# A change to a kernel

A Trainium2 kernel in Tile. Each change is traced through the code before it is run; then its result is given, and at the end why.

## The inputs

From the reference program:

~~~python
D_MODEL = 1024
BATCH = 1
SEQ = 256
DEPTH = 1
CONV_DIM = D_MODEL
CONV_WIDTH = 31
GMLP_DIM = D_MODEL
GMLP_HEADS = 8
GMLP_HEAD_DIM = GMLP_DIM // GMLP_HEADS
CHUNK = 128
N_EXPERTS = 32
TOP_K = 4
D_EXPERT = D_MODEL
SWIGLU_ALPHA = 1.702
SWIGLU_LIMIT = 7.0
MOE_BLOCK = 256
LN_EPS = 1e-5
DEEPNORM_ALPHA = (2.0 * DEPTH) ** 0.25
DEEPNORM_BETA = (8.0 * DEPTH) ** -0.25
N_MOD = 6
IN_WIDTHS = (CONV_DIM, CONV_DIM, GMLP_DIM, GMLP_DIM, D_MODEL, D_MODEL)
IN_DIM = sum(IN_WIDTHS)
IN_SPLITS = tuple(int(s) for s in np.cumsum(IN_WIDTHS)[:-1])
kernel_name = "conformer_gmlp_moe_deepnorm_block"
_first_inputs = setup_inputs
_narrow_inputs = setup_inputs
~~~

The reference program's inputs, by name, type and shape:

~~~text
x: float32 [1, 256, 1024]
c: float32 [1, 1024]
w_ada: float32 [1, 1024, 6144]
b_ada: float32 [1, 6144]
w_in: float32 [1, 1024, 6144]
b_in: float32 [1, 6144]
conv_w: float32 [1, 31, 1024]
conv_b: float32 [1, 1024]
ln_a_g: float32 [1, 1024]
ln_a_b: float32 [1, 1024]
w_pa: float32 [1, 1024, 1024]
b_pa: float32 [1, 1024]
ln_v_g: float32 [1, 1024]
ln_v_b: float32 [1, 1024]
w_s: float32 [1, 8, 128, 128]
b_s: float32 [1, 8, 128]
w_pb: float32 [1, 1024, 1024]
b_pb: float32 [1, 1024]
w_out: float32 [1, 1024, 1024]
b_out: float32 [1, 1024]
post1_g: float32 [1, 1024]
post1_b: float32 [1, 1024]
w_router: float32 [1, 1024, 32]
b_router: float32 [1, 32]
w_up: float32 [1, 32, 1024, 2048]
b_up: float32 [1, 32, 2048]
w_down: float32 [1, 32, 1024, 1024]
b_down: float32 [1, 32, 1024]
post2_g: float32 [1, 1024]
post2_b: float32 [1, 1024]
~~~

## The kernel

This version passes the check below. Parts that the changes do not touch are left out, as marked.

~~~python
from contextlib import ExitStack
import concourse.bass as bass
import concourse.tile as tile
from concourse import mybir
from concourse._compat import with_exitstack
F32 = mybir.dt.float32
F32R = mybir.dt.float32r
BF16 = mybir.dt.bfloat16
I32 = mybir.dt.int32
U32 = mybir.dt.uint32
AF = mybir.ActivationFunctionType
ALU = mybir.AluOpType
AX = mybir.AxisListType
ET = mybir.EngineType
PSUM = bass.MemoryType.PSUM
P = 128
D = 1024
T = 256
KC = D // P
NE = 32
# ... lines 21 to 26 left out
NRAW = 4
# ... lines 28 to 33 left out
def tile_decoder_block(ctx: ExitStack, tc: tile.TileContext,
                       x, c, w_ada, b_ada, w_in, b_in, conv_w, conv_b, ln_a_g, ln_a_b, w_pa, b_pa,
                       ln_v_g, ln_v_b, w_s, b_s, w_pb, b_pb, w_out, b_out, post1_g, post1_b,
                       w_router, b_router, w_up, b_up, w_down, b_down, post2_g, post2_b, out):
    nc = tc.nc
    V, S, G, PE = nc.vector, nc.scalar, nc.gpsimd, nc.tensor
    cst = ctx.enter_context(tc.tile_pool(name="cst", bufs=1))
    wp = ctx.enter_context(tc.tile_pool(name="wp", bufs=UNITS))
# ... lines 42 to 46 left out
    ctx.enter_context(tc.manual_schedule(engines={ET.PE, ET.SP}))
    in_order = tc.manual_schedule(engines={ET.Activation, ET.DVE, ET.Pool})
    in_order.__enter__()
    def dbg(name, ap):
        if DBG is not None:
            DBG(nc, name, ap)
    def unit(name, dtype=F32):
        return wp.tile([P, 2048], dtype, tag="w", name=name)
    def unit_kt(name, dtype=F32):
        return unit(name, dtype).rearrange("p (k t) -> p k t", k=KC)
    def unit_jd(name, dtype=F32):
        return unit(name, dtype).rearrange("p (j d) -> p j d", j=2)
    def kt(t):
        return t.rearrange("p (k t) -> p k t", k=KC)
    def jd(t):
        return t.rearrange("p (j d) -> p j d", j=2)
    def hilo(name):
        return [unit_kt(name + "h", F32R), unit_kt(name + "l", F32R)]
    def ztile(name):
        return psz.tile([P, 512], F32, tag="z", name=name)
    def ttile(name):
        return pst.tile([P, 512], F32, tag="t", name=name)
    def ytile(name):
        return psy.tile([P, 512], F32, tag="y", name=name)
    xt = unit_jd("xt")
    U_a, U_b = unit("U_a"), unit("U_b")
    U_c, U_d, U_e, U_f = unit("U_c"), unit("U_d"), unit("U_e"), unit("U_f")
    acc = unit_kt("acc")
    raws = [unit_kt(f"raw{i}") for i in range(NRAW)]
    hls = [hilo(f"hl{i}") for i in range(2)]
    hT = cT = hilo("hT")
    gT = mT = hilo("gT")
    xn, sgA, h2 = jd(U_a), kt(U_a), jd(U_a)
    sgB, h2T = kt(U_b), kt(U_b)
# ... lines 81 to 87 stand in the diff
    start_raws = (raws + [acc] + [kt(u) for u in (U_b, U_c, U_d, U_e)])[:8]
    def raw_of(i):
        return start_raws[i] if i < 8 else raws[i % NRAW]
    released = set()
    def fetch():
        while taken[1] < len(plan):
            i = taken[1]
            last = i - NRAW if i >= 8 + NRAW else i % NRAW if i > 7 else None
            if last is not None and last not in released:
                return
            w, col0 = plan[i]
            nc.sync.dma_start(raw_of(i), w[0].rearrange("(k p) n -> p k n", p=P)[:, :, col0:col0 + T])
            taken[1] += 1
    def take(w, col0):
        i = taken[0]
        assert i < taken[1] and plan[i][1] == col0 and plan[i][0].tensor.name == w.tensor.name, (i, col0)
        taken[0] += 1
        return i
    def release(i):
        released.add(i)
        fetch()
    rows = pp1.tile([P, 4, P], F32, name="rows")
    V.memset(rows, 0.0)
# ... lines 111 to 113 left out
    crow = pp1.tile([KC, P], F32, name="crow")
# ... lines 115 to 126 left out
    def bcast_row(src, name):
        t = pp1.tile([P, D], F32, tag="bc", name=name, bufs=3)
        nc.sync.dma_start(t, src.to_broadcast([P, D]))
        return t
    zp = pp1.tile([P, KC * (T + TAPS - 1)], F32, name="zp")
    ws_raw = zp[:, :D].rearrange("p (h s) -> p h s", h=8)
    zpv = zp.rearrange("p (k t) -> p k t", k=KC)
    yo = [zp[:, i * 512:(i + 1) * 512] for i in range(2)]
    rsw = zp[:, 1024:1024 + T]
    gate1 = pp1.tile([P, D], F32, name="gate1")
    ident = cst.tile([P, P], F32, name="ident")
    G.memset(ident, 0.0)
    G.affine_select(out=ident, in_=ident, compare_op=ALU.not_equal, fill=1.0, base=0,
                    pattern=[[-1, P]], channel_multiplier=1)
# ... lines 141 to 146 left out
    G.iota(iota, pattern=[[1, P]], base=0, channel_multiplier=0, allow_small_or_imprecise_dtypes=True)
    iotap = cst.tile([P, 1], F32, name="iotap")
    G.iota(iotap, pattern=[[0, 1]], base=0, channel_multiplier=1, allow_small_or_imprecise_dtypes=True)
    iotaq = cst.tile([P, 4], F32, name="iotaq")
    G.iota(iotaq, pattern=[[-1, 4]], base=0, channel_multiplier=1, allow_small_or_imprecise_dtypes=True)
    fg, bg, pg, late = [], [], [], []
    def run_late():
        while late:
            late.pop(0)()
    def work(n, p=0):
        for i in range(n):
            for q in (fg, bg, fg, pg):
                if q:
                    q.pop(0)()
        for _ in range(min(4 if p < 48 else 0, len(fg))):
            fg.pop(0)()
    def rsqrt_ops(y, v, t, scale=1.0):
        yi = y.bitcast(I32)
        ops = [lambda: V.tensor_scalar(v, v, scale, EPS, op0=ALU.mult, op1=ALU.add),
               lambda: V.tensor_scalar(yi, v.bitcast(I32), 1, None, op0=ALU.logical_shift_right),
               lambda: V.tensor_scalar(yi, yi, -1, 0x5F3759DF, op0=ALU.mult, op1=ALU.add)]
        for _ in range(3):
            if v.shape[-1] == 1:
                ops += [lambda: V.scalar_tensor_tensor(t, y, v, y, op0=ALU.mult, op1=ALU.mult)]
            else:
                ops += [lambda: V.tensor_tensor(t, y, y, ALU.mult), lambda: V.tensor_tensor(t, t, v, ALU.mult)]
            ops += [lambda: V.tensor_scalar(t, t, -0.5, 1.5, op0=ALU.mult, op1=ALU.add),
                    lambda: V.tensor_tensor(y, y, t, ALU.mult)]
# ... lines 175 to 181 left out
    def affine_ops(dst, src, g, b, name):
        ops, mu, rs = ln_ops(src, name)
        return ops + [lambda: V.scalar_tensor_tensor(dst, src, mu, g, op0=ALU.subtract, op1=ALU.mult),
                      lambda: V.scalar_tensor_tensor(dst, dst, rs, b, op0=ALU.mult, op1=ALU.add)]
# ... lines 186 to 197 left out
    def split_into(dst, k, full):
        S.activation(dst[0][:, k, :], full, AF.Copy)
        late.append(lambda: V.tensor_tensor(dst[1][:, k, :], full, dst[0][:, k, :], ALU.subtract))
    pr = cst.tile([P, 4, P], F32, name="pr")
    cond = cst.tile([P, KC], F32, name="cond")
    modc = cst.tile([P, 16], F32, name="modc")
    def mod_rows(h):
        unit_no = take(w_ada, h * T)
        w = raw_of(unit_no)
        ps = ytile(f"psmod{h}")
        for kk in range(2):
            for g in range(4):
                k = g * 2 + kk
                PE.matmul(ps[g * 32:(g + 1) * 32, :T], cond[:, k:k + 1].to_broadcast([P, 32]),
# ... lines 212 to 214 left out
        return r, lambda: S.activation(r, ps[:, :T], AF.Copy)
    def mod_col(h, r):
        tp = ttile(f"tpmod{h}")
        for q in range(2):
            PE.matmul(tp[:, q:q + 1], r[:, q * P:(q + 1) * P], gsel, start=True, stop=True)
        V.scalar_tensor_tensor(modc[:, h * 2:(h + 1) * 2], tp[:, 0:2], 1.0 if h >= 4 else 0.0,
# ... lines 221 to 230 left out
    def split_upto(n):
        while nsplit[0] <= min(n, len(parts) - 1):
# ... lines 233 to 240 left out
            S.activation(hl[0][:, :, cs], raw[:, :, cs], AF.Copy)
# ... lines 242 to 249 left out
    def mm3(ps, a, b):
        for k in range(KC):
            PE.matmul(ps, a[0][k], b[0][k], start=k == 0, stop=False)
            PE.matmul(ps, a[0][k], b[1][k], start=False, stop=False)
        for k in range(KC):
            PE.matmul(ps, a[1][k], b[0][k], start=False, stop=k == KC - 1)
    def ksl(a, lo, hi):
        return [a[:, k, lo:hi] for k in range(KC)]
# ... lines 258 to 276 left out
    def run_steps(steps):
        after = None
        for i, (p, f) in enumerate(steps):
            if p is not None:
# ... lines 281 to 283 left out
            ev = f()
            if after:
                after()
            after = ev
            if p is not None:
# ... lines 289 to 293 left out
    def conv_tap(w, k):
        i = w * KC + k
        return pr[:, 1 + i // 124, i % 124:i % 124 + 1]
    def tap(k, w):
        if w == 0:
            V.tensor_scalar(acc[:, k, :], zpv[:, k, 0:T], conv_tap(0, k), pr[:, 0, 48 + k:49 + k],
                            op0=ALU.mult, op1=ALU.add)
        else:
            V.scalar_tensor_tensor(acc[:, k, :], zpv[:, k, w:w + T], conv_tap(w, k), acc[:, k, :],
                                   op0=ALU.mult, op1=ALU.add)
    def pool_tap(k, w):
        if w == 0:
            S.activation(acc[:, k, :], zpv[:, k, 0:T], AF.Identity, scale=conv_tap(0, k), bias=pr[:, 0, 48 + k:49 + k])
        else:
            t = pp1.tile([P, T], F32, tag="ptap", name=f"pt{k}_{w}", bufs=3)
            S.activation(t, zpv[:, k, w:w + T], AF.Copy, scale=conv_tap(w, k))
            G.tensor_tensor(acc[:, k, :], acc[:, k, :], t, ALU.add)
    def emit_gate(ch, ps):
        S.activation(sg[:, ch, :], ps, AF.Sigmoid, bias=pr[:, 0, 8 + ch:9 + ch])
    def emit_val(ch, ps):
        V.scalar_tensor_tensor(zpv[:, ch, TAPS - 1:], ps, pr[:, 0, ch:ch + 1], sg[:, ch, :],
                               op0=ALU.add, op1=ALU.mult)
# ... lines 316 to 320 left out
    def emit_v(j, u, ps):
        V.tensor_tensor(vt[:, j, u * T:(u + 1) * T], ps, row_bc["bv"][:, u * T:(u + 1) * T], ALU.add)
        late.append(lambda: S.activation(vt[:, j, u * T:(u + 1) * T], vt[:, j, u * T:(u + 1) * T], AF.Gelu))
    def emit_u(ch, ps):
        S.activation(uT[:, ch, :], ps, AF.Gelu, bias=pr[:, 0, 16 + ch:17 + ch])
# ... lines 326 to 330 left out
        G.affine_select(out=ws_raw, in_=ws_raw, compare_op=ALU.is_ge, fill=0.0, base=0,
                        pattern=[[0, 8], [-1, P]], channel_multiplier=1)
    def ws_T(hh):
        tp = ttile(f"tpws{hh}")
        for q in range(4):
            transpose(tp[:, q * P:(q + 1) * P], ws_raw[:, hh * 4 + q, :])
        return lambda: S.activation(wT[:, hh * 4:(hh + 1) * 4, :], tp.rearrange("p (h t) -> p h t", h=4), AF.Copy)
    def mix(h):
        tp = ttile(f"tpmix{h}")
        for j in range(2):
            PE.matmul(tp[:, j * P:(j + 1) * P], vt[:, j, h * P:(h + 1) * P], wT[:, h, :], start=True, stop=True)
        def ev():
            gf = pp1.tile([P, T], F32, tag="chk", name=f"gf{h}", bufs=2)
            V.tensor_tensor(gf.rearrange("p (j t) -> p j t", j=2), tp[:, :T].rearrange("p (j t) -> p j t", j=2),
                            bs[:, h:h + 1, :].to_broadcast([P, 2, P]), ALU.add)
            V.tensor_tensor(gf, gf, uT[:, h, :], ALU.mult)
            split_into(gT, h, gf)
        return ev
    mods = [(dst[:, q * T:(q + 1) * T], 8 + i * 4 + q)
            for i, dst in enumerate((gate1, shift2, scale2, gate2)) for q in range(4)]
    pend = []
    def mod_a():
        dst, h = mods.pop(0)
        r, ev = mod_rows(h)
        pend.append((dst, h, r))
        return ev
    def mod_b():
        dst, h, r = pend.pop(0)
        ps = ytile(f"psbc{h}")
        PE.matmul(ps[:, :T], gsel.to_broadcast([P, P]), r, start=True, stop=False)
        for q in range(2):
            row = h * 2 + q
            PE.matmul(ps[:, q * P:(q + 1) * P], ident[:, row:row + 1].to_broadcast([P, P]), rows[:, 3, :],
                      start=False, stop=q == 1)
        return lambda: S.activation(dst, ps[:, :T], AF.Copy)
    def emit_sig(dst, col):
        return lambda ch, ps: S.activation(dst[:, ch, :], ps, AF.Sigmoid, bias=pr[:, 0, col + ch:col + ch + 1])
    def emit_pb(ch, ps):
        V.scalar_tensor_tensor(sgB[:, ch, :], ps, pr[:, 0, 80 + ch:81 + ch], sgB[:, ch, :], op0=ALU.add, op1=ALU.mult)
    def emit_pa(ch, ps):
        V.scalar_tensor_tensor(sgA[:, ch, :], ps, pr[:, 0, 72 + ch:73 + ch], sgA[:, ch, :], op0=ALU.add, op1=ALU.mult)
# ... lines 372 to 374 left out
    wr = cst.tile([P, KC, NE], F32, name="wr")
# ... lines 376 to 383 left out
    def loads_v():
        nc.sync.dma_start(br, b_router.to_broadcast([P, NE]))
        row_bc.update(bv=bcast_row(b_in[:, 3 * D:4 * D], "bv"), lvg=bcast_row(ln_v_g, "lvg"),
                      lvb=bcast_row(ln_v_b, "lvb"))
        nc.sync.dma_start(bs.rearrange("p h t -> p (h t)"), b_s.rearrange("o h t -> o (h t)").to_broadcast([P, D]))
# ... lines 389 to 391 left out
    def first_expert():
        V.tensor_scalar(tri, iota, iotap, None, op0=ALU.is_gt)
# ... lines 394 to 402 left out
        V.tensor_scalar(kbase[:, 0:1], gf0, iotap, 65536.0, op0=ALU.is_equal, op1=ALU.mult)
        V.tensor_tensor(kbase[:, 0:1], kbase[:, 0:1], iotap, ALU.subtract)
    ag = dense_cm(w_in, D, hT, emit_gate, "ag")
    av = dense_cm(w_in, 0, hT, emit_val, "av")
    vv = dense_tm(w_in, 3 * D, hT, emit_v, "v")
    uu = dense_cm(w_in, 2 * D, hT, emit_u, "u")
    gb = dense_cm(w_in, 5 * D, hT, emit_sig(sgB, 40), "gb")
    ga = dense_cm(w_in, 4 * D, hT, emit_sig(sgA, 32), "ga")
# ... lines 411 to 425 left out
    def chan_sum(src, name):
        ps = ytile(name)
# ... lines 428 to 431 left out
        return csum, lambda: S.activation(csum, ps[:, :T], AF.Copy, scale=-1.0 / D if src is acc else 1.0 / D)
    def to_rows(col, name):
        ps = ytile(name)
        for j in range(2):
            PE.matmul(ps[:, j * P:(j + 1) * P], col[:, j:j + 1].to_broadcast([P, P]), ident, start=True, stop=True)
# ... lines 437 to 441 left out
    def conv_mean1():
        sums["mean"], ev = chan_sum(acc, "psmu")
        return ev
    def conv_mean2():
        ps = ytile("psmub")
        PE.matmul(ps[:, :T], gsel.to_broadcast([P, P]), sums["mean"], start=True, stop=True)
        def ev():
            for k in range(KC):
                V.tensor_tensor(acc[:, k, :], acc[:, k, :], ps[:, :T], ALU.add)
                S.activation(sq[:, k, :], acc[:, k, :], AF.Square)
        return ev
    def conv_var0():
        sums["var"], ev = chan_sum(sq, "psvar")
        return ev
    def conv_var1():
        ps = ytile("psvarc")
        for j in range(2):
            PE.matmul(ps[:, j:j + 1], sums["var"][:, j * P:(j + 1) * P], gsel, start=True, stop=True)
        def ev():
            V.tensor_copy(cm[:, :, 0], ps[:, 0:2])
            run(rsqrt_ops(cm[:, :, 1], cm[:, :, 0], cm[:, :, 2]))
        return ev
    def conv_var2():
        ps = to_rows(cm[:, :, 1], "psvarb")
        def ev():
            S.activation(rsw, ps, AF.Copy)
            for k in range(KC):
                fg.append(lambda k=k: conv_a(k))
                if k:
                    fg.append(lambda k=k - 1: conv_b_(k))
            fg.append(lambda: conv_b_(KC - 1))
        return ev
    def conv_a(k):
        V.scalar_tensor_tensor(acc[:, k, :], acc[:, k, :], pr[:, 0, 56 + k:57 + k], rsw, op0=ALU.mult, op1=ALU.mult)
        S.activation(sq[:, k, :], acc[:, k, :], AF.Sigmoid, bias=pr[:, 0, 64 + k:65 + k])
    def conv_b_(k):
        V.scalar_tensor_tensor(acc[:, k, :], acc[:, k, :], pr[:, 0, 64 + k:65 + k], sq[:, k, :],
                               op0=ALU.add, op1=ALU.mult)
        split_into(cT, k, acc[:, k, :])
    def pre_pa():
        flush()
        bout = row_bc["bout"]
        V.tensor_tensor(bout, bout, gate1, ALU.mult)
        for j in range(2):
            fg.append(lambda j=j: V.scalar_tensor_tensor(xt[:, j, :], xt[:, j, :], ALPHA, bout,
                                                         op0=ALU.mult, op1=ALU.add))
# ... lines 488 to 496 left out
    def wo_step(j, n, u):
        if u == 0:
            wops[n] = ztile(f"wop{j}{n}")
        ps = wops[n]
        mm3(ps[:, u * T:(u + 1) * T], [ksl(a, j * P, (j + 1) * P) for a in mT],
            [ksl(a, 0, T) for a in hl_of(wo[n * 4 + u * 2])])
        def ev():
            cols = slice(n * 512, (n + 1) * 512)
            V.tensor_tensor(yo[n], ps, gate1[:, cols], ALU.mult)
            V.tensor_tensor(xt[:, j, cols], yo[n], xt[:, j, cols], ALU.add)
            if n == 0:
                wops["ln"] = affine_ops(xt[:, j, :], xt[:, j, :], row_bc["p1g"], row_bc["p1b"], f"lnp{j}")
            wops["ln"].pop(0)()
            if n:
                fg.extend(wops["ln"] + affine_ops(h2[:, j, :], xt[:, j, :], scale2, shift2, f"ln2{j}"))
        return ev if u else None
# ... lines 513 to 515 left out
    def lookahead(seq, i):
        lim = [q for q, _ in seq[i:] if q is not None][:3]
        return max(seq[i][0], min(lim[-1], seq[i][0] + (2 if seq[i][0] < 63 else 4)))
    upto, nmod = -1, 8
    for i, (p, f) in enumerate(seq):
        if f is mod_a:
            plan.append((w_ada, nmod * T))
            nmod += 1
        elif p is not None:
# ... lines 525 to 529 left out
    transpose(tpc[:, :KC], crow)
    S.activation(cond, tpc[:, :KC], AF.Sigmoid)
    V.tensor_tensor(cond, cond, tpc[:, :KC], ALU.mult)
    lnx = [ln_ops(xt[:, j, :], f"ln0{j}") for j in range(2)]
    both(lnx[0][0], lnx[1][0])
    for j in range(2):
        V.tensor_scalar(xn[:, j, :], xt[:, j, :], lnx[j][1], lnx[j][2], op0=ALU.subtract, op1=ALU.mult)
    rs_ = {}
    xps = []
    for h in range(9):
        if h < 8:
            rs_[h], ev = mod_rows(h)
            ev()
        if h == 1:
            tp = ttile("tp_rows")
            for i in range(4):
                transpose(tp[:, i * P:(i + 1) * P], rows[:, i, :])
            V.tensor_copy(pr.rearrange("p a b -> p (a b)"), tp)
            for kp in range(KC // 2):
# ... lines 549 to 556 left out
        if h > 4:
            for k in (2 * (h - 5), 2 * (h - 5) + 1):
                hf = pp1.tile([P, T], F32, tag="chk", name=f"hf{k}", bufs=2)
                V.tensor_scalar(hf, xps[k // 2][:, k % 2 * T:(k % 2 + 1) * T], modc[:, 8 + k:9 + k], modc[:, k:k + 1],
                                op0=ALU.mult, op1=ALU.add)
# ... lines 562 to 565 left out
    def reg(i, hi, engs):
        return nc.values_load(tabi[0:1, i:i + 1], min_val=0, max_val=hi, engines=engs)
    def load_expert(r):
        e = reg(r, NE - 1, [ET.SP]) if r else nc.values_load(e0i, min_val=0, max_val=NE - 1, engines=[ET.SP])
        kw = {} if r == 0 else dict(cond=nact_l > r - 1)
        tiles = []
        for h in range(2):
            for q in range(4):
                t = unit(f"u{r}{h}{q}").rearrange("p (k a n) -> p k a n", k=2, a=2)
                nc.sync.dma_start(t.rearrange("p k a n -> p (k a) n"), w_up[0][bass.ds(e, 1)].rearrange(
                    "o (p k) (a n) -> p (o k a) n", p=P, a=2)[:, q * 4:(q + 1) * 4, h * 512:(h + 1) * 512], **kw)
                tiles.append(t)
        for q in range(4):
            t = unit(f"d{r}{q}").rearrange("p (k n) -> p k n", k=2)
            nc.sync.dma_start(t, w_down[0][bass.ds(e, 1), q * T:(q + 1) * T, :].rearrange(
                "o (k p) n -> p (o k) n", p=P), **kw)
            tiles.append(t)
        return tiles
    run_steps(seq)
    flush()
    run_late()
    first = load_expert(0)
    dbg("x1", xt)
    dbg("h2", h2)
    p1.__exit__(None, None, None)
    wk = ctx.enter_context(tc.tile_pool(name="wk", bufs=1))
    zb = [ztile(f"zb{i}") for i in range(4)]
    tb = [ttile(f"tb{i}") for i in range(2)]
    yb = [ytile(f"yb{i}") for i in range(2)]
    xh, xl = hT
    aTh, aTl = gT
# ... lines 597 to 603 stand in the diff
            hi, lo = [t[:, i % 2 * 512:(i % 2 + 1) * 512] for t in stage[i // 2 % 2]]
            S.activation(hi, srcs[i], AF.Copy)
            V.tensor_tensor(lo, srcs[i], hi, ALU.subtract)
            return hi, lo
        done = [part(i) for i in range(3)]
        for i in range(len(srcs)):
            if i + 3 < len(srcs):
                done.append(part(i + 3))
            yield done[i]
    def up_parts(U):
        return parts_ahead([U[k // 2][:, k % 2, a, :] for k in range(KC) for a in range(2)])
    def down_parts(Dt):
        return parts_ahead([Dt[k // 2][:, k % 2, n * 512:(n + 1) * 512] for k in range(KC) for n in range(2)])
    early = up_parts(first[0:4])
    early_w = next(early)
    for j in range(2):
        js = slice(j * P, (j + 1) * P)
        for i, tp in enumerate((tb, yb)[j]):
            ks = slice(i * 4, i * 4 + 4)
            for k in range(4):
                transpose(tp[:, k * P:(k + 1) * P], h2[:, j, i * 4 + k:D:KC])
            v = tp.rearrange("p (k t) -> p k t", k=4)
            S.activation(h2T[:, ks, js], v, AF.Copy)
            S.activation(xh[:, ks, js], v, AF.Copy)
            V.tensor_tensor(xl[:, ks, js], v, xh[:, ks, js], ALU.subtract)
    logits = cst.tile([P, 2, NE], F32, name="logits")
    lgT = cst.tile([P, T], F32, name="lgT")
    m8 = cst.tile([P, 2, 8], F32, name="m8")
    i8 = cst.tile([P, 2, 8], U32, name="i8")
    i8f = cst.tile([P, 2, 4], F32, name="i8f")
    ew = cst.tile([P, 2, 4], F32, name="ew")
    es = cst.tile([P, 2, 2], F32, name="es")
    wd = cst.tile([P, 2, NE], F32, name="wd")
    oh = cst.tile([P, 4, NE], F32, name="oh")
    wdT = cst.tile([NE, T], F32, name="wdT")
    cnt = cst.tile([NE, 4], F32, name="cnt")
    mkT = cst.tile([NE, T], F32, name="mkT")
    cmp = cst.tile([NE, NE], F32, name="cmp")
    wR = cst.tile([P, 2, NE], F32, name="wR")
    trow = cst.tile([1, 4, NE], F32, name="trow")
# ... lines 644 to 649 stand in the diff
        for kk in range(2):
            for g in range(4):
                PE.matmul(tb[0][g * NE:(g + 1) * NE, :T], wr[:, g * 2 + kk, :], h2T[:, g * 2 + kk, :],
                          start=kk == 0, stop=kk == 1)
        S.activation(lgT, tb[0][:, :T], AF.Copy)
        for j in range(2):
            PE.matmul(tb[1][:, j * NE:(j + 1) * NE], lgT[:, j * P:(j + 1) * P], esel, start=True, stop=True)
        V.tensor_tensor(logits, tb[1][:, :2 * NE].rearrange("p (j e) -> p j e", j=2),
                        br[:, None, :].to_broadcast([P, 2, NE]), ALU.add)
        for j in range(2):
            V.max(m8[:, j, :], logits[:, j, :])
            V.max_index(i8[:, j, :], m8[:, j, :], logits[:, j, :])
            V.tensor_scalar(ew[:, j, :], m8[:, j, 0:4], m8[:, j, 0:1], None, op0=ALU.subtract)
        V.tensor_copy(i8f, i8[:, :, 0:4])
        S.activation(ew, ew, AF.Exp)
        V.tensor_reduce(es[:, :, 0], ew, axis=AX.X, op=ALU.add)
        V.reciprocal(es[:, :, 1], es[:, :, 0])
        V.tensor_tensor(ew, ew, es[:, :, 1:2].to_broadcast([P, 2, 4]), ALU.mult)
        for j in range(2):
            for q in range(4):
                V.tensor_scalar(oh[:, q, :], iota[:, :NE], i8f[:, j, q:q + 1], ew[:, j, q:q + 1],
                                op0=ALU.is_equal, op1=ALU.mult)
            V.tensor_tensor(oh[:, 0:2, :], oh[:, 0:2, :], oh[:, 2:4, :], ALU.add)
            V.tensor_tensor(wd[:, j, :], oh[:, 0, :], oh[:, 1, :], ALU.add)
    def counts():
        for j in range(2):
            transpose(yb[0][:NE, j * P:(j + 1) * P], wd[:, j, :])
    def counts_v():
        V.tensor_copy(wdT, yb[0][:NE, :T])
        V.tensor_scalar(mkT, wdT, 0.0, None, op0=ALU.is_gt)
        V.tensor_reduce(cnt[:, 0:1], mkT, axis=AX.X, op=ALU.add)
        V.scalar_tensor_tensor(cnt[:, 1:2], cnt[:, 0:1], 64.0, kbase[:NE, 0:1], op0=ALU.mult, op1=ALU.add)
    def ranks():
        PE.matmul(yb[1][:NE, :NE], cnt[:, 1:2].to_broadcast([NE, NE]), ident[:NE, :NE], start=True, stop=True)
    def ranks_v():
        V.tensor_scalar(cmp, yb[1][:NE, :NE], cnt[:, 1:2], None, op0=ALU.is_gt)
        V.tensor_reduce(cnt[:, 2:3], cmp, axis=AX.X, op=ALU.add)
        V.tensor_scalar(perm[:NE, :], iota[:NE, :NE], cnt[:, 2:3], None, op0=ALU.is_equal)
    def tables():
        PE.matmul(tb[0][0:1, :NE], cnt[:, 0:1], perm[:NE, :], start=True, stop=True)
        PE.matmul(tb[0][0:1, NE:2 * NE], iotap[:NE, :], perm[:NE, :], start=True, stop=True)
        for j in range(2):
            PE.matmul(tb[1][:, j * NE:(j + 1) * NE], wdT[:, j * P:(j + 1) * P], perm[:NE, :], start=True, stop=True)
        PE.matmul(yb[0][:, :NE], iotap[:NE, 0:1].to_broadcast([NE, P]), perm[:NE, :], start=True, stop=True)
    def tables_v():
        V.tensor_copy(trow[:, 0:2, :], tb[0][0:1, :2 * NE].rearrange("p (a e) -> p a e", a=2))
        V.tensor_copy(tabf[:, 0:NE], trow[:, 1, :])
        for q, lim in enumerate((0.0, 32.0, 64.0, 128.0)):
            V.tensor_scalar(trow[:, 2, 1:], trow[:, 0, 1:], lim, None, op0=ALU.is_gt)
            V.tensor_reduce(tabf[:, 32 + q:33 + q], trow[:, 2, 1:], axis=AX.X, op=ALU.add)
        V.tensor_copy(tabi, tabf)
    def weights_v():
        V.tensor_copy(wR, tb[1][:, :2 * NE].rearrange("p (j e) -> p j e", j=2))
        V.tensor_scalar(mR, wR, 0.0, None, op0=ALU.is_gt)
        for q in range(4):
            V.tensor_scalar(sel[:, q, :], yb[0][:, :NE], 4.0, iotaq[:, q:q + 1], op0=ALU.mult, op1=ALU.is_equal)
    def positions():
        pp = yb[1]
        PE.matmul(pp[:, 0:NE], tri, mR[:, 0, :], start=True, stop=True)
        PE.matmul(pp[:, NE:2 * NE], tri, mR[:, 1, :], start=True, stop=False)
        PE.matmul(pp[:, NE:2 * NE], onesb, mR[:, 0, :], start=False, stop=True)
    def positions_v():
        V.tensor_scalar(pos, wR, 0.0, 1000.0, op0=ALU.is_le, op1=ALU.mult)
        V.tensor_tensor(pos, pos, yb[1][:, :2 * NE].rearrange("p (j e) -> p j e", j=2), ALU.add)
    def up_biases(q):
        for b in range(4):
            cc = q * 4 + b
            PE.matmul(yb[0][:, cc * NE:(cc + 1) * NE], bup[:, b * P:(b + 1) * P], sel[:, q, :],
                      start=True, stop=True)
    def up_biases_v():
        V.tensor_copy(bupT.rearrange("p c r -> p (c r)"), yb[0])
# ... lines 721 to 734 stand in the diff
        S.activation(t, gsel, AF.Sigmoid)
    def spread(ops, n):
        return [ops[i:i + n] for i in range(0, len(ops), n)]
    def large_up(banks, ahead, w, between):
        for i in range(2 * KC):
            k, a = i // 2, i % 2
            w = w or next(ahead)
            for c in range(4):
                o = banks[c][:, a * T:(a + 1) * T]
                ws = [t[:, c * P:(c + 1) * P] for t in w]
                PE.matmul(o, ws[0], xh[:, k, :], start=i == 0, stop=False)
                PE.matmul(o, ws[0], xl[:, k, :], start=False, stop=False)
                PE.matmul(o, ws[1], xh[:, k, :], start=False, stop=i == 2 * KC - 1)
            w = None
            run(between[i] if i < len(between) else [])
    def large_act(r, h, banks):
        nm = f"e{r}L{h}"
        ops = []
        for i in range(0, 4, 2):
            g, s, l = [wk.tile([P, 512], F32, tag=t, name=f"{nm}{t}{i}") for t in "gsl"]
            g2, l2 = [t.rearrange("p (c t) -> p c t", c=2) for t in (g, l)]
            cs = slice(h * 4 + i, h * 4 + i + 2)
            def lin(c, src, g2=g2, l2=l2):
# ... lines 758 to 762 left out
            ops += lin(i, banks[i]) + lin(i + 1, banks[i + 1]) + [
                lambda g=g, s=s: S.activation(s, g, AF.Sigmoid, scale=SWISH),
                lambda l=l: V.tensor_scalar(l, l, -LIMIT, 1.0, op0=ALU.max, op1=ALU.add),
                lambda g=g, s=s: V.tensor_tensor(g, g, s, ALU.mult),
                lambda g=g, l=l: V.tensor_tensor(g, l, g, ALU.mult),
                lambda g2=g2, cs=cs: S.activation(aTh[:, cs, :], g2, AF.Copy),
                lambda g2=g2, cs=cs: V.tensor_tensor(aTl[:, cs, :], g2, aTh[:, cs, :], ALU.subtract)]
        return ops
    def large_down(r, Dt, between):
        nm = f"e{r}Ly"
        for i, w in enumerate(down_parts(Dt)):
            k, n = i // 2, i % 2
            for j in range(2):
                js = slice(j * P, (j + 1) * P)
                o = zb[j * 2 + n]
                PE.matmul(o, aTh[:, k, js], w[0], start=k == 0, stop=False)
                PE.matmul(o, aTh[:, k, js], w[1], start=False, stop=False)
                PE.matmul(o, aTl[:, k, js], w[0], start=False, stop=k == KC - 1)
            run(between[i] if i < len(between) else [])
        for j in range(2):
            for n in range(2):
                cols = slice(n * 512, (n + 1) * 512)
                t = wk.tile([P, 512], F32, tag="gsl"[n], name=f"{nm}t{j}{n}")
                V.scalar_tensor_tensor(t, zb[j * 2 + n], wR[:, j, r:r + 1], gate2w[:, cols],
                                       op0=ALU.mult, op1=ALU.mult)
                V.tensor_tensor(yacc[:, j, cols], yacc[:, j, cols], t, ALU.add)
    def one_hots(r):
        Gt = wk.tile([P, 2, P], F32, tag="G", name=f"G{r}", bufs=2)
        Gw = wk.tile([P, 2, P], F32, tag="Gw", name=f"Gw{r}", bufs=2)
        for j in range(2):
            V.tensor_scalar(Gt[:, j, :], iota, pos[:, j, r:r + 1], None, op0=ALU.is_equal)
        for j in range(2):
            V.tensor_scalar(Gw[:, j, :], iota, pos[:, j, r:r + 1], wR[:, j, r:r + 1],
                            op0=ALU.is_equal, op1=ALU.mult)
        return Gt, Gw
# ... lines 798 to 811 stand in the diff
            V.tensor_copy(xT[:, 0:4, :M], tps[0][:, :, :M])
            S.activation(xT[:, 4:8, :M], tps[1][:, :, :M], AF.Copy)
        tp = yb[0]
        for j in range(2):
            for g in range(ng):
                PE.matmul(tp[g * M:(g + 1) * M, j * P:(j + 1) * P], Gw[:, j, :M], ident, start=True, stop=True)
        return lambda: V.tensor_copy(gwT, tp[:, :T].rearrange("p (j t) -> p j t", j=2))
    def swiglu(r, h, M, zs, act):
        C = 512 * M // P
        g, s, l = [wk.tile([P, 512], F32, tag=t, name=f"e{r}M{M}{h}{t}")[:, :C] for t in "gsl"]
        V.tensor_scalar(g, zs[0], LIMIT, None, op0=ALU.min)
        S.activation(s, g, AF.Sigmoid, scale=SWISH)
# ... lines 824 to 844 stand in the diff
        w = next(ahead)
        for a in range(2):
            PE.matmul(zs[a], sel[:, a * 2 + h, r:r + 1].to_broadcast([P, P]), bup, start=True, stop=False)
        for k in range(KC):
            for a in range(2):
                PE.matmul(zs[a], xmh[:, k, :], w[0], start=False, stop=False)
                PE.matmul(zs[a], xmh[:, k, :], w[1], start=False, stop=False)
                PE.matmul(zs[a], xml[:, k, :], w[0], start=False, stop=k == KC - 1)
                w = next(ahead, None)
            if k in pieces:
                pieces[k]()
    def medium_T(act, h):
        for b in range(4):
            transpose(tb[h][:, b * P:(b + 1) * P], act[:, h, b * P:(b + 1) * P])
        hilo_of((amh, aml), slice(h * 4, h * 4 + 4), tb[h].rearrange("p (k m) -> p k m", k=4))
    def medium_down(r, Dt, act, gwT, Y):
        ahead = down_parts(Dt)
        for k in range(KC):
            if k == 4:
                medium_T(act, 1)
            for n in range(2):
                w = next(ahead)
                PE.matmul(yb[n], amh[:, k, :], w[0], start=k == 0, stop=False)
                PE.matmul(yb[n], amh[:, k, :], w[1], start=False, stop=False)
# ... lines 869 to 888 stand in the diff
                    for g in range(ng):
# ... lines 890 to 902 stand in the diff
        def nest(lst):
            if not lst:
                return
            (cond, M), rest = lst[0], lst[1:]
            with tc.If(cond) as cm:
                f(M)
            if rest:
                with cm.Else():
                    nest(rest)
        lst = [(nact > r - 1, 32)]
        for n, M in ((n32, 64), (n64, 128), (n128, 256)):
# ... lines 914 to 955 stand in the diff
        counts, counts_v, ranks, ranks_v, tables, tables_v, weights_v, positions, positions_v)] + [
        [lambda q=q: up_biases(q)] for q in range(4)] + [[up_biases_v]])
# ... lines 958 to 980 stand in the diff
                slot(s)
                s += 1
                if s in stops or s == NE:
                    break
# ... lines 985 to 992 stand in the diff
    S.dma_start(p2g, post2_g.to_broadcast([P, D]))
    S.dma_start(p2b, post2_b.to_broadcast([P, D]))
    for j in range(2):
        run(affine_ops(yacc[:, j, :], yacc[:, j, :], p2g, p2b, f"lnf{j}"))
        nc.sync.dma_start(out[0, j * P:(j + 1) * P, :], yacc[:, j, :])
_INS = ["x", "c", "w_ada", "b_ada", "w_in", "b_in", "conv_w", "conv_b", "ln_a_g", "ln_a_b", "w_pa", "b_pa",
        "ln_v_g", "ln_v_b", "w_s", "b_s", "w_pb", "b_pb", "w_out", "b_out", "post1_g", "post1_b",
        "w_router", "b_router", "w_up", "b_up", "w_down", "b_down", "post2_g", "post2_b"]
_OUTS = [((1, T, D), "float32")]
def kernel(**inputs):
    import numpy as _np
    import concourse.bacc as _bacc
    import concourse.tile as _tile
    from concourse import mybir as _mybir
    from concourse.bass_utils import run_bass_kernel_spmd as _run
    nc = _bacc.Bacc("TRN2", target_bir_lowering=False, num_devices=1)
    arrays, args = {}, []
    for name in _INS:
        a = _np.ascontiguousarray(inputs[name])
        arrays[f"in_{name}_dram"] = a
        args.append(nc.dram_tensor(f"in_{name}_dram", a.shape, _mybir.dt.from_np(a.dtype), kind="ExternalInput").ap())
    for i, (shape, dtype) in enumerate(_OUTS):
        dt = _mybir.dt.from_np(_np.dtype(dtype))
# ... lines 1016 to 1021 left out
~~~

## The check

Each version is built for the chip and then run in the instruction-level simulator with its race detector on. The run must end, and the outputs must be finite and agree with the reference within bounds. A version can fail by a data race, a semaphore race, a deadlock, NaN or inf, wrong values, a read of memory that it has not written, or a refusal by the build. The simulator fills memory that was never written with NaN and refuses most reads of bytes that still belong to an earlier tile. Tile gives a tile its slot at its first write; tiles of one tag take their slots in the order in which the code first writes them, while other ready work may be reordered; a deadlock over slots is found when the kernel is built. The race detector takes semaphore waits and drains, with what follows from them, as order. Queue order serves between TensorE's matmuls and transposes, except in the row-tile case below; on another engine it does not order a compute instruction's write after an earlier compute instruction's read, whatever the distance. It also counts as data races, when nothing orders them, two engines on one PSUM bank and 32-partition quadrant, reads included; two matmuls from different row tiles of one tiling mode into one bank and quadrant; and two Pool instructions in which different Q7 cores both read or both write the same 16 partitions, the cores being counted from each operand's start partition. A wait on an engine's compute instruction covers its earlier compute instructions. Most reads of SBUF or PSUM bytes last written under another tensor's name are refused, padding included.

## Change 1, to the kernel above

~~~diff
--- before.py
+++ after.py
@@ -81,7 +81,7 @@
     vt, uT = jd(U_c), kt(U_d)
     scale2, shift2 = U_c[:, :D], U_d[:, :D]
     wT, bs = [U_e[:, i * D:(i + 1) * D].rearrange("p (h t) -> p h t", h=8) for i in range(2)]
-    gate2, bdn = U_e[:, :D], U_e[:NE, D:]
+    gate2 = U_e[:, :D]
     sg, sq = kt(U_f), kt(U_f)
     plan = [(w_ada, h * T) for h in range(8)]
     taken = [0, 0]
@@ -597,7 +597,8 @@
     (xmh, amh), (xml, aml) = [[t[:, :, i * P:(i + 1) * P] for i in range(2)] for t in gT]
     bup = wk.tile([P, 512], F32, name="bup")
     nc.gpsimd.dma_start(bup, b_up[0].rearrange("e (q n) -> (e q) n", n=512))
-    nc.gpsimd.dma_start(bdn, b_down[0])
+    bdn = wk.tile([P, D], F32, name="bdn")
+    nc.gpsimd.dma_start(bdn[:NE, :], b_down[0])
     stage = [[t.rearrange("p k t -> p (k t)")[:, i * D:(i + 1) * D] for t in hls[0]] for i in range(2)]
     def parts_ahead(srcs):
         def part(i):
@@ -644,6 +645,8 @@
     tabi = cst.tile([1, 40], I32, name="tabi")
     mR = cst.tile([P, 2, NE], BF16, name="mR")
     pos = cst.tile([P, 2, NE], F32, name="pos")
+    gate2w = wk.tile([P, D], F32, name="gate2w")
+    S.activation(gate2w, gate2, AF.Copy)
     sel = wk.tile([P, 4, NE], F32, name="sel")
     bupT = wk.tile([P, 16, NE], F32, name="bupT")
     def top_experts():
@@ -721,14 +724,13 @@
     def down_biases():
         for n in range(2):
             for j in range(2):
-                PE.matmul((tb, yb)[n][j], wdT[:, j * P:(j + 1) * P], bdn[:, n * 512:(n + 1) * 512], start=True, stop=True)
+                PE.matmul((tb, yb)[n][j], wdT[:, j * P:(j + 1) * P], bdn[:NE, n * 512:(n + 1) * 512], start=True, stop=True)
     def down_biases_v(n, j):
         cols = slice(n * 512, (n + 1) * 512)
         t = wk.tile([P, 512], F32, tag="gsl"[j], name=f"bd{j}{n}", bufs=1)
-        V.tensor_tensor(t, (tb, yb)[n][j], gate2[:, cols], ALU.mult)
+        V.tensor_tensor(t, (tb, yb)[n][j], gate2w[:, cols], ALU.mult)
         V.scalar_tensor_tensor(yacc[:, j, cols], xt[:, j, cols], ALPHA, t, op0=ALU.mult, op1=ALU.add)
     yacc = xt
-    gate2w = wk.tile([P, D], F32, name="gate2w")
     cengs = [ET.PE, ET.Activation, ET.DVE]
     def preload():
         t = cst.tile([P, 1], F32, tag="pre", name="pre", bufs=2)
@@ -798,14 +800,14 @@
     def hilo_of(dst, ks, src):
         S.activation(dst[0][:, ks, :], src, AF.Copy)
         V.tensor_tensor(dst[1][:, ks, :], src, dst[0][:, ks, :], ALU.subtract)
-    def gather(r, M, Gt, Gw, xT, gwT):
+    def gather(r, M, Gt, Gw, xT, gwT, split=False):
         ng = P // M
         tps = [t.rearrange("p (k m) -> p k m", k=4) for t in tb]
         for kp in range(2):
             for k in range(4):
                 for j in range(2):
                     PE.matmul(tps[kp][:, k, :M], h2[:, j, kp * 4 + k:D:KC], Gt[:, j, :M], start=j == 0, stop=j == 1)
-        if M == P:
+        if split:
             for kp in range(2):
                 hilo_of((xmh, xml), slice(kp * 4, kp * 4 + 4), tps[kp])
         else:
@@ -824,21 +826,24 @@
         V.tensor_scalar(l, zs[1], LIMIT, -LIMIT, op0=ALU.min, op1=ALU.max)
         V.tensor_tensor(g, g, s, ALU.mult)
         V.scalar_tensor_tensor(act[:, h, :C], l, 1.0, g, op0=ALU.add, op1=ALU.mult)
-    def small_up(r, U, h, M, xT, act, mid=None):
+    def small_up(r, U, h, M, xT, act, banks, mid=None):
         ng = P // M
         C = 512 // ng
-        z = zb[h * 2].rearrange("p (a n) -> p a n", a=2)
+        z = banks[0].rearrange("p (a n) -> p a n", a=2)
+        zs = [z[:, a, :C] for a in range(2)] if ng > 1 else banks
         for a in range(2):
             for g in range(ng):
-                PE.matmul(z[g * M:(g + 1) * M, a, :C], sel[:, a * 2 + h, r:r + 1].to_broadcast([P, M]),
-                          bup[:, g * C:(g + 1) * C], start=a == 0, stop=False)
+                PE.matmul(zs[a][g * M:(g + 1) * M], sel[:, a * 2 + h, r:r + 1].to_broadcast([P, M]),
+                          bup[:, g * C:(g + 1) * C], start=a == 0 or ng == 1, stop=False)
         for k in range(KC):
-            for g in range(ng):
-                PE.matmul(z[g * M:(g + 1) * M, :, :C], xT[:, k, :M], U[k // 2][:, k % 2, :, g * C:(g + 1) * C],
-                          start=False, stop=k == KC - 1)
+            w, last = U[k // 2][:, k % 2], k == KC - 1
+            for g in range(ng if ng > 1 else 0):
+                PE.matmul(z[g * M:(g + 1) * M, :, :C], xT[:, k, :M], w[:, :, g * C:(g + 1) * C], start=False, stop=last)
+            for a in range(2 if ng == 1 else 0):
+                PE.matmul(zs[a], xT[:, k, :], w[:, a, :], start=False, stop=last)
             if mid and k == 3:
                 mid()
-        swiglu(r, h, M, [z[:, a, :C] for a in range(2)], act)
+        swiglu(r, h, M, zs, act)
     def medium_up(r, U, h, pieces):
         zs = zb[h * 2:h * 2 + 2]
         ahead = up_parts(U)
@@ -869,20 +874,19 @@
                 PE.matmul(yb[n], aml[:, k, :], w[0], start=False, stop=k == KC - 1)
             if k == 0:
                 swiglu(r, 1, P, zb[2:4], act)
-        scatter(gwT, Y)
-    def act_T(r, aT, act, h, M):
+        scatter(gwT, Y, zb)
+    def act_T(aT, act, h, M, tp):
         nb = 4 * M // P
-        tp = tb[h]
         for b in range(nb):
             transpose(tp[:, b * P:(b + 1) * P], act[:, h, b * P:(b + 1) * P])
         V.tensor_copy(aT[:, h * 4:(h + 1) * 4, :M].rearrange("p (g b) m -> p b g m", b=nb),
                       tp[:, :nb * P].rearrange("p (b g m) -> p b g m", b=nb, g=P // M))
-    def small_down(r, Dt, M, act, aT, gwT, Y):
+    def small_down(Dt, M, act, aT, gwT, Y, banks):
         ng, nb = P // M, 4 * M // P
         py = yb
         for h in range(2):
             if h:
-                act_T(r, aT, act, 1, M)
+                act_T(aT, act, 1, M, tb[1])
             for n in range(2):
                 cols = slice(n * 512, (n + 1) * 512)
                 for b in range(nb):
@@ -890,13 +894,13 @@
                         k = h * 4 + g * nb + b
                         PE.matmul(py[n][g * M:(g + 1) * M, :], aT[:, k, :M], Dt[k // 2][:, k % 2, cols],
                                   start=h == 0 and b == 0, stop=h == 1 and b == nb - 1)
-        scatter(gwT, Y)
-    def scatter(gwT, Y):
+        scatter(gwT, Y, banks)
+    def scatter(gwT, Y, banks):
         for n in range(2):
             cols = slice(n * 512, (n + 1) * 512)
             V.tensor_tensor(Y[:, cols], yb[n], gate2w[:, cols], ALU.mult)
             for j in range(2):
-                ps = zb[n * 2 + j]
+                ps = banks[n * 2 + j]
                 PE.matmul(ps, gwT[:, j, :], Y[:, cols], start=True, stop=True)
                 V.tensor_tensor(yacc[:, j, cols], yacc[:, j, cols], ps, ALU.add)
     def arms(r, f):
@@ -914,42 +918,44 @@
             if r * (M // 2 + 1) <= T * 4:
                 lst.insert(0, (n > r - 1, M))
         nest(lst)
-    def expert(r, W, hot, nxt):
+    def pieces(r, W, hot, aside=False):
         Gt, Gw = hot
         xy = wk.tile([P, D], F32, tag="xy", name=f"xy{r}")
         xT = xy.rearrange("p (k m) -> p k m", k=KC)
         gwT = wk.tile([P, 2, P], F32, tag="gwT", name=f"gwT{r}")
         aT = wk.tile([P, KC, P], F32, tag="aT", name=f"aT{r}")
         act = wk.tile([P, 2, 512], F32, tag="act", name=f"act{r}")
+        z0 = [yb[1], tb[1]] if aside else zb[0:2]
+        z1 = zb[0:2] if aside else zb[2:4]
         def up0(M):
             preload()
             if M == 256:
                 return large_up(zb, up_parts(W[0:4]), None, [])
-            ev = gather(r, M, Gt, Gw, xT, gwT)
-            if M == P:
+            split = M == P and not aside
+            ev = gather(r, M, Gt, Gw, xT, gwT, split)
+            if split:
                 return medium_up(r, W[0:4], 0, {0: ev})
-            small_up(r, W[0:4], 0, M, xT, act)
-            ev()
+            if aside:
+                ev()
+            small_up(r, W[0:4], 0, M, xT, act, z0)
+            if not aside:
+                ev()
         def up1(M):
             preload()
             if M == 256:
                 return large_up(tb + yb, up_parts(W[4:8]), None, spread(large_act(r, 0, zb), 2))
-            if M == P:
+            if M == P and not aside:
                 return medium_up(r, W[4:8], 1, {0: lambda: swiglu(r, 0, P, zb[0:2], act), 4: lambda: medium_T(act, 0)})
-            small_up(r, W[4:8], 1, M, xT, act, lambda: act_T(r, aT, act, 0, M))
+            small_up(r, W[4:8], 1, M, xT, act, z1, lambda: act_T(aT, act, 0, M, zb[2] if aside else tb[0]))
         def down(M):
-            if M >= P:
+            if M >= P and not aside:
                 preload()
-            if M == P:
+            if M == P and not aside:
                 return medium_down(r, W[8:12], act, gwT, xy)
             if M == 256:
                 return large_down(r, W[8:12], spread(large_act(r, 1, tb + yb), 3))
-            small_down(r, W[8:12], M, act, aT, gwT, xy)
-        arms(r, up0)
-        arms(r, up1)
-        hot = one_hots(nxt) if nxt is not None else None
-        arms(r, down)
-        return hot
+            small_down(W[8:12], M, act, aT, gwT, xy, (tb + tb) if aside else zb)
+        return up0, up1, down
     order = [0, 8, 9, 1, 10, 2, 11, 3, 12, 4, 13, 5, 14, 6, 7, 15] + list(range(16, NE))
     top_experts()
     large_up(zb, early, early_w, [[]] * A0 + [[f] for f in (
@@ -958,23 +964,32 @@
     dbg("dt", tabi)
     nact_l = reg(32, NE - 1, [ET.SP])
     loaded = {1: load_expert(order[1])}
+    hot = one_hots(order[1])
+    nact = reg(32, NE - 1, cengs)
+    n32, n64, n128 = [reg(33 + q, NE - 1, cengs) for q in range(3)]
+    aside = pieces(order[1], loaded.pop(1), hot, True)
+    arms(order[1], aside[0])
     large_up(tb + yb, up_parts(first[4:8]), None, spread(large_act(0, 0, zb), 2))
-    V.tensor_copy(gate2w, gate2)
+    loaded[2] = load_expert(order[2])
+    arms(order[1], aside[1])
     large_down(0, first[8:12], spread(large_act(0, 1, tb + yb), 3) + [[], [down_biases], []] + [
         [lambda n=n, j=j: down_biases_v(n, j)] for n in range(2) for j in range(2)])
     in_order.__exit__(None, None, None)
-    state = dict(hot=one_hots(order[1]))
-    nact = reg(32, NE - 1, cengs + [ET.SP])
-    n32, n64, n128 = [reg(33 + q, NE - 1, cengs) for q in range(3)]
+    state = dict(hot=one_hots(order[2]))
+    arms(order[1], aside[2])
     def slot(s):
         if s + 1 in stops or s + 1 == NE:
             nxt = None
         else:
             nxt = order[s + 1]
             loaded[s + 1] = load_expert(nxt)
-        state["hot"] = expert(order[s], loaded.pop(s), state["hot"], nxt)
+        up0, up1, down = pieces(order[s], loaded.pop(s), state["hot"])
+        arms(order[s], up0)
+        arms(order[s], up1)
+        state["hot"] = one_hots(nxt) if nxt is not None else None
+        arms(order[s], down)
     def tail(s):
-        with tc.If(nact > order[s] - 1):
+        with tc.If(nact_t > order[s] - 1):
             loaded[s] = load_expert(order[s])
             state["hot"] = one_hots(order[s])
             while True:
@@ -985,8 +1000,9 @@
             if s < NE:
                 tail(s)
     stops = (16, 18, 20, 24)
-    for s in range(1, stops[0]):
+    for s in range(2, stops[0]):
         slot(s)
+    nact_t = reg(32, NE - 1, cengs + [ET.SP])
     tail(stops[0])
     pg2 = unit("pg2").rearrange("p (a d) -> p a d", a=2)
     p2g, p2b = pg2[:, 0], pg2[:, 1]
~~~

### Trace

1. The diff in order.
 - `bdn` moves from the second half of U_e to its own `wk` tile [P, D], loaded through `bdn[:NE, :]`.
 - `gate2w` is created earlier and filled by `S.activation(gate2w, gate2, AF.Copy)`. The bias step now reads it, and the late `V.tensor_copy` goes.
 - `gather` takes `split`; `small_up`, `act_T`, `small_down` and `scatter` take PSUM banks as arguments.
 - `small_up` gains a path for ng == 1, that is M = 128.
 - `expert` becomes `pieces`, which returns up0, up1 and down. With `aside` it uses z0 = [yb[1], tb[1]] and z1 = zb[0:2].
 - Expert 8 (order[1]) is interleaved with expert 0: up0 before expert 0's second up half, up1 before its down, down after it.
 - `load_expert(order[2])` moves earlier. `nact` drops SP, and `nact_t` with SP serves `tail`. The slot loop starts at 2.

2. bdn and gate2. Who writes bdn before `down_biases`? `nc.gpsimd.dma_start(bdn[:NE, :], b_down[0])` fills partitions 0 to 31, all 1024 columns. The matmul reads `bdn[:NE, n * 512:(n + 1) * 512]`, with wdT also on 32 partitions. Rows 32 to 127 are never read. gate2w is SBUF to SBUF on ScalarE, 1024 columns, written in full before any `gate2w[:, cols]` read. Its source is filled by the `mods` evictions, popped before `run_steps` ends. Tile orders both reads after their writes.

3. Space. bdn adds 4096 bytes, so the sum is taken. Units allocated at the start: xt, U_a to U_f, acc, four raws, four hls, two hT, two gT, which is 20. At 8192 bytes that is 163840 if UNITS is 20; its line is left out. Printed `wk` tiles: bup 2048, bdn 4096, gate2w 4096, sel 512, bupT 2048, g/s/l 6144, G and Gw 4096, xy 4096, gwT 1024, aT 4096, act 4096: 36352. Printed `cst` tiles come to about 10100 bytes. Total about 210300 against the about 208 KiB that the Trainium skill gives as usable after the descriptor scratch. The unseen constants (tri, onesb, br, perm, esel and the like) take perhaps 2 KiB of the remaining about 2.5. The printed lines fit, but the total is not closed exactly.

4. Can expert 8 reach the 256 arm, where `large_up(zb, ...)` would wipe expert 0's live zb? `arms` inserts an arm only if `r * (M // 2 + 1) <= T * 4`. For r = 8: M = 64 gives 8·33 = 264, M = 128 gives 8·65 = 520, M = 256 gives 8·129 = 1032 > 1024. The 256 arm is not built. It is also unneeded: eight experts with at least 129 tokens need 1032 of the 1024 assignments.

5. aside[0] against live banks. Expert 0's first half sits in zb[0..3] until `large_act(0, 0, zb)`. gather writes tb[0], tb[1] and yb[0]. small_up writes yb[1], and tb[1] only for M = 128. zb is untouched. `ev()` copies yb[0] to gwT before `small_up`. tb[1] is rewritten after `S.activation(xT[:, 4:8, :M], ...)` read it, which Tile orders. The earlier users of tb and yb (tables, positions, up_biases) were read out by their `_v` functions.

6. M = 128 shapes. ng = 1, C = 512, `zs = banks`, and `zs[a][0:128]` is one whole 2 KiB bank. `start=a == 0 or ng == 1` starts both banks, so each gets its clear. Then k = 0..7 accumulate `w[:, a, :]`, 512 columns, stopping at k = 7. For M = 32: C = 128, z is [P, 2, 256], four column groups, start only at a = 0. The second half then overwrites cleared bits, which is the PSUM idiom the Trainium skill gives for groups sharing a bank. The output of `z[g * M:(g + 1) * M, :, :C]` is 256 columns. All legal.

7. Does aside M = 128 damage expert 0's SBUF? xmh, xml, amh and aml alias gT, which holds expert 0's aTh and aTl. `split = M == P and not aside` is false, so xT is filled instead. up1 and down likewise skip the medium paths. `stage` in hls[0] is untouched, since small_up reads the raw fp32 weights. `up_parts(first[4:8])` is a lazy generator, iterated only after aside[0].

8. aside[1]. Expert 0's second half now lives in tb + yb. zb was emptied by large_act(0,0), spread in twos over 16 `between` places: 12 printed ops plus two groups of four `lin` results, whose lines are left out. small_up writes zb[0:2]; `mid` at k = 3 calls `act_T(aT, act, 0, M, zb[2])`. tb and yb stay whole. swiglu's g, s and l precede large_act(0,1)'s first writes on those tags, in code order.

9. aside[2]. large_act(0,1) takes 8 places, then `[]`, down_biases, `[]` and four bias evictions: 15 of 16. After that tb and yb are free. act_T uses tb[1], py is yb, and the banks are tb[0], tb[1], tb[0], tb[1]. Each scatter write restarts the bank after V's add read it. aT, act, gwT and xT survive in SBUF: bufs=1, and the next `pieces` tiles are first written in slot 2.

10. Slots and deadlock. Lasting units after phase one: xt, U_a, two hT, two gT, two hls[0]: 8. With 20 there are 12 left, U_e now among them. Expert 0 fills 12. After its first half, four free to W8[0:4], so aside[0] can run. Those four then serve W8[4:8], and first[4:8] serve W8[8:12]. aside[1] frees W8[4:8], and W9 follows. No compute waits on a later load. U_e is released after the gate2w copy, which depends only on first[0] through `early`. No cycle.

11. Registers and conditions. The arms use PE, ACT and DVE only and contain no DMA, so `cengs` covers them. `tail` loads inside an If that covers SP through `nact_t`, set before its use. If expert 8 is inactive, its loads and all arms are skipped together. G and Gw (bufs=2) hold experts 8 and 9; the third write comes after expert 8's last read in up0. `loaded.pop(1)` and `loaded[2]` match slots 2 onward. The `pieces` parameter in medium_up shadows the function harmlessly.

12. Weighing. The riskiest new access is expert 8 running over banks while expert 0 is live in zb. It is closed by z0 = [yb[1], tb[1]], by z1 with zb[2], and by the `r * (M // 2 + 1)` test. What remains open is the thin space margin and the unprinted handling of an If inside the in-order section. No printed line leads to a failure, so the forecast is that it passes.

Verdict before the run: it passes the check (chance of passing: 80 in 100).

### Result

The version passed the check.

## Why change 1 passed

A near version deadlocked:

~~~text
DeadlockException: Deadlock detected!
Tile u803_3972 (needed by I-3973, InstDMACopy from kernel.py::575) is waiting for a slot of tag 'w' of pool 'wp' (bufs=20); all of that tag's slots are held by U_a_78, U_e_82, d00_3561, d01_3563, d02_3565, d03_3567, gTh_95, gTl_96, hTh_93, hTl_94, hl0h_89, hl0l_90, u010_3553, u011_3555, u012_3557, u013_3559, u800_3966, u801_3968, u802_3970, xt_77.
Tile G1_5381 (needed by I-5383, InstTensorScalarPtr from kernel.py::793) is waiting for a slot of tag 'G' of pool 'wk' (bufs=2); all of that tag's slots are held by G8_3990, G9_4820.
[cut]
~~~

From that version to this one (the hunks that bear on the fault; 2 others are left out):

~~~diff
--- before.py
+++ after.py
@@ -82,5 +82,5 @@
     scale2, shift2 = U_c[:, :D], U_d[:, :D]
     wT, bs = [U_e[:, i * D:(i + 1) * D].rearrange("p (h t) -> p h t", h=8) for i in range(2)]
-    gate2, bdn = U_e[:, :D], U_e[:NE, D:]
+    gate2 = U_e[:, :D]
     sg, sq = kt(U_f), kt(U_f)
     plan = [(w_ada, h * T) for h in range(8)]
@@ -598,5 +598,6 @@
     bup = wk.tile([P, 512], F32, name="bup")
     nc.gpsimd.dma_start(bup, b_up[0].rearrange("e (q n) -> (e q) n", n=512))
-    nc.gpsimd.dma_start(bdn, b_down[0])
+    bdn = wk.tile([P, D], F32, name="bdn")
+    nc.gpsimd.dma_start(bdn[:NE, :], b_down[0])
     stage = [[t.rearrange("p k t -> p (k t)")[:, i * D:(i + 1) * D] for t in hls[0]] for i in range(2)]
     def parts_ahead(srcs):
@@ -645,4 +646,6 @@
     mR = cst.tile([P, 2, NE], BF16, name="mR")
     pos = cst.tile([P, 2, NE], F32, name="pos")
+    gate2w = wk.tile([P, D], F32, name="gate2w")
+    S.activation(gate2w, gate2, AF.Copy)
     sel = wk.tile([P, 4, NE], F32, name="sel")
     bupT = wk.tile([P, 16, NE], F32, name="bupT")
@@ -722,12 +725,11 @@
         for n in range(2):
             for j in range(2):
-                PE.matmul((tb, yb)[n][j], wdT[:, j * P:(j + 1) * P], bdn[:, n * 512:(n + 1) * 512], start=True, stop=True)
+                PE.matmul((tb, yb)[n][j], wdT[:, j * P:(j + 1) * P], bdn[:NE, n * 512:(n + 1) * 512], start=True, stop=True)
     def down_biases_v(n, j):
         cols = slice(n * 512, (n + 1) * 512)
         t = wk.tile([P, 512], F32, tag="gsl"[j], name=f"bd{j}{n}", bufs=1)
-        V.tensor_tensor(t, (tb, yb)[n][j], gate2[:, cols], ALU.mult)
+        V.tensor_tensor(t, (tb, yb)[n][j], gate2w[:, cols], ALU.mult)
         V.scalar_tensor_tensor(yacc[:, j, cols], xt[:, j, cols], ALPHA, t, op0=ALU.mult, op1=ALU.add)
     yacc = xt
-    gate2w = wk.tile([P, D], F32, name="gate2w")
     cengs = [ET.PE, ET.Activation, ET.DVE]
     def preload():
@@ -964,10 +966,9 @@
     loaded = {1: load_expert(order[1])}
     hot = one_hots(order[1])
-    nact = reg(32, NE - 1, cengs + [ET.SP])
+    nact = reg(32, NE - 1, cengs)
     n32, n64, n128 = [reg(33 + q, NE - 1, cengs) for q in range(3)]
     aside = pieces(order[1], loaded.pop(1), hot, True)
     arms(order[1], aside[0])
     large_up(tb + yb, up_parts(first[4:8]), None, spread(large_act(0, 0, zb), 2))
-    V.tensor_copy(gate2w, gate2)
     loaded[2] = load_expert(order[2])
     arms(order[1], aside[1])
~~~

The narrow place is the 20-slot tag `w`. Eight units last: xt, U_a, two hT, two gT, two hl0. Expert 0 takes 12, and its four first-half units give their slots to expert 8's first four. `aside[0]` needs all four before expert 0's second half can release anything.

The near version kept U_e alive: `down_biases` read `bdn` in it, and `V.tensor_copy(gate2w, gate2)` stood after `aside[0]`. Nine units lasted, so d03 used one of the four freed slots and only u800, u801 and u802 fitted. The message lists exactly this: U_e held, u803 waiting, u010 to u013 still held. They are released only behind `aside[0]`, which closes the cycle. The wait for G1 behind G8 and G9 is likely downstream.

Here `bdn` has its own `wk` tile, and `S.activation(gate2w, gate2, AF.Copy)` comes before `top_experts()`. U_e's last read therefore precedes `aside[0]`, and u803 fits. The rule is Tile's slot accounting, shown by the message.

The same diff takes SP out of `nact`. SP's part in expert 8's If, queued behind loads that still wait for slots, could also have blocked; the message does not name it, and that change alone was not run.

On a chip. No chip run of this version is shown, and a pass in the simulator leaves that open.

The trace in hindsight. The forecast was right. Step 10 decided it: 8 lasting units plus 12, with U_e released after a copy that needs only first[0]. `next(early)` makes four parts, all from U[0], so that holds.

Step 9 does not agree with the trace's own count: "takes 8 places" and "15 of 16". Step 8's 12 printed operations plus eight from `lin` make 20, which in threes is 7 places, then 14 of 16. The `lin` body is left out, so the eight is itself a guess; the order is unaffected.

The result settles step 3's thin space margin and step 12's doubt about an If in the in-order section. Step 12 named the banks as riskiest; the near run points to slots.

To carry over. When an expert is interleaved before an older one has released its weights, count every holder of the shared slot tag at that point, including a unit kept alive only by a late read of one of its slices.
